# A change to a kernel

A Trainium2 kernel in raw Bass. Each change is traced through the code before it is run; then its result is given, and at the end why.

## The inputs

From the reference program:

~~~python
D_MODEL = 1024
BATCH = 1
SEQ = 256
DEPTH = 2
CHUNK = 64
HEAD_DIM = 64
ROPE_THETA = 10000.0
EPS = 1e-6
A_Q_HEADS = (D_MODEL // 2) // HEAD_DIM
A_KV_HEADS = A_Q_HEADS // 4
A_WINDOW = 128
A_PREV_CHUNKS = A_WINDOW // CHUNK
B_KEY_DIM = 128
B_VAL_DIM = 128
B_HEADS = (D_MODEL // 2) // B_VAL_DIM
B_BLOCK = 32
C_HEADS = D_MODEL // HEAD_DIM
C_PREV_CHUNKS = 8
REL_CLIP = 128
D_FF = 2816
CONV_WIDTH = 3
A_Q_DIM = A_Q_HEADS * HEAD_DIM
A_KV_DIM = A_KV_HEADS * HEAD_DIM
B_QK_DIM = B_HEADS * B_KEY_DIM
B_V_DIM = B_HEADS * B_VAL_DIM
EVEN_IN = A_Q_DIM + 2 * A_KV_DIM + 2 * B_QK_DIM + 2 * B_V_DIM
EVEN_MIX = A_Q_DIM + B_V_DIM
EVEN_SPLITS = (A_Q_DIM,
               A_Q_DIM + A_KV_DIM,
               A_Q_DIM + 2 * A_KV_DIM,
               A_Q_DIM + 2 * A_KV_DIM + B_QK_DIM,
               A_Q_DIM + 2 * A_KV_DIM + 2 * B_QK_DIM,
               A_Q_DIM + 2 * A_KV_DIM + 2 * B_QK_DIM + B_V_DIM)
C_DIM = C_HEADS * HEAD_DIM
ODD_IN = 3 * C_DIM
DEPTH_2 = 1
def setup_inputs(seed=0):
    out = dict(first_inputs(seed))
    for name, value in second_inputs(seed + 1).items():
        if name != "x":
            out[name + "_2"] = value
    return out
def setup_inputs(seed=0):
    import zlib
    import numpy as np
    out = dict(_drawn_inputs(seed))
    spreads = {}
    factors = {'even_sinks': 8.0,
     'hgrn_norm_w': 2.735,
     'ffn_conv_b': 3.299,
     'g_mix_2': 3.317,
     'b_forget_2': 40.728,
     'g_q_moba_2': 8.0,
     'g_k_moba_2': 8.0,
     'g_q_fox_2': 8.0,
     'g_k_fox_2': 8.0,
     'g_q_mem_2': 8.0,
     'g_k_mem_2': 8.0,
     'g_mem_2': 8.0,
     'g_ffn_2': 4.08}
    for name, (base, spread) in spreads.items():
        noise = np.random.default_rng([zlib.crc32(name.encode()), seed]).standard_normal(out[name].shape)
        drawn = base * np.exp(spread * noise) if base else spread * noise
        out[name] = jnp.asarray(drawn.astype(out[name].dtype))
    for name, factor in factors.items():
        out[name] = (out[name] * factor).astype(out[name].dtype)
    return out
~~~

## The kernel

This version passes the check below. Parts that the changes do not touch are left out, as marked.

~~~python
from contextlib import ExitStack
import numpy as np
import concourse.bass as bass
from concourse import mybir
F32 = mybir.dt.float32
F32R = mybir.dt.float32r
U32 = mybir.dt.uint32
ALU = mybir.AluOpType
ACT = mybir.ActivationFunctionType
AX = mybir.AxisListType
P = 128
S = 256
NT = S // P
D = 1024
# ... lines 15 to 17 left out
HD = 64
EPS = 1e-6
MASKED = -3.0e38
CHUNK = 64
BLK = 32
# ... lines 23 to 27 left out
STREAM = [
# ... lines 29 to 33 left out
    ("moba_qk", 8, 1, 1024), ("both_v", 8, 1, 1024), ("fox_qk", 8, 1, 1024), ("mem_q", 8, 1, 512), ("forget", 1, 8, 128),
    ("gates", 24, 8, 128), ("branches", 12, 4, 256), ("merge_out", 8, 1, 1024),
    ("lead2", 6, 4, 256), ("up2", 38, 8, 128), ("down2", 22, 1, 1024),
]
FIRST, COUNT, WIDTH, NK, COLS = {}, {}, [], {}, {}
for _name, _n, _k, _c in STREAM:
    FIRST[_name], COUNT[_name], NK[_name], COLS[_name] = len(WIDTH), _n, _k, _c
    WIDTH += [_k * _c] * _n
UNITS = len(WIDTH)
# ... lines 43 to 47 left out
DIST = {"up0": (1, 0), "up1": (1, 0), "up2": (1, 0), "odd_qk": (7, 1), "odd_out": (7, 1), "lead1": (7, 1),
        "gates": (7, 1), "branches": (7, 1), "merge_out": (7, 1), "lead2": (7, 1)}
STEP, LINE = 16, 128
LO_RING, HI_RING = RAW * UNIT + LINE + STEP, RAW * UNIT + LINE + 7 * STEP
def ring():
# ... lines 53 to 56 left out
    for n in range(UNITS):
        both, last_owner = [], -1
        for i, size in enumerate((HI_RING, LO_RING)):
# ... lines 60 to 63 left out
            rest = STEP * ((7, 0)[i] - DIST.get(names[n], (0, 0))[i]) % LINE
# ... lines 65 to 74 left out
AT, GIVER = ring()
# ... lines 76 to 80 left out
def constants():
    f = np.float32
    tok = np.arange(S, dtype=f)[:, None]
    inv = f(10000.0) ** (-np.arange(0, HD, 2, dtype=f) / f(HD))
    ang = tok * inv[None, :]
    inv2 = f(1.0) / (f(500000.0) ** (np.arange(8, dtype=f) * f(2.0) / f(16)))
    ang2 = tok * inv2[None, :]
    def by_tile(a):
        return a.reshape(NT, P, -1).transpose(1, 0, 2).reshape(P, -1)
    rope_a = np.concatenate([by_tile(np.cos(ang)), by_tile(np.sin(ang)), by_tile(-np.sin(ang))], 1)
    rope_m = np.concatenate([by_tile(np.cos(ang2)), by_tile(np.sin(ang2)), by_tile(-np.sin(ang2))], 1)
    q = np.arange(P)[:, None]
    k = np.arange(S)[None, :]
    def scores_mask(ok):
        return np.concatenate([np.where(ok(q, k[:, :P]), 0, MASKED), np.where(ok(q + P, k), 0, MASKED)], 1)
    window = scores_mask(lambda a, b: (b // CHUNK <= a // CHUNK) & (b // CHUNK >= a // CHUNK - 2))
    causal = scores_mask(lambda a, b: b <= a)
    m, l = np.arange(P)[:, None], np.arange(P)[None, :]
# ... lines 99 to 111 stand in the diff
        return list(w[:, cols].reshape(-1, P, len(cols)))
    def columns(w, cols, width=P):
        return [w[:, cols[c:c + width]].reshape(-1, P, width).transpose(1, 0, 2).reshape(P, -1) for c in range(0, len(cols), width)]
    def by_k(w):
        return [x[:, c:c + UNIT] for x in columns(w, r(w.shape[1]), 256) for c in (0, UNIT)]
    def up(w):
        return by_k(w[:, two[:LEADS * 256]]) + columns(w, two[LEADS * 256:])
    r = np.arange
    heads = np.concatenate([r(HD * x, HD * x + HD) for p in range(4) for x in (p, 4 + p)] + [r(512, 768)])
    two = np.concatenate([np.concatenate([r(P * j, P * j + P), FF + r(P * j, P * j + P)]) for j in range(KF)])
    pairs = np.concatenate([np.concatenate([r(P * j, P * j + P), D + r(P * j, P * j + P)]) for j in range(8)])
    even, odd, w2 = a["even_w_in"][0], a["odd_w_in"][0], a["w_in_2"][0]
    u = rows(even, heads) + columns(even, r(1280, 1792)) + columns(even, r(768, 1280))
    i = even[:, 1792:2304].reshape(4, 2, P, 512).transpose(0, 2, 1, 3).reshape(4, P, UNIT)
    u += list(i) + by_k(even[:, 2304:2816]) + by_k(a["w_mem_kv_2"][0])
    out = rows(a["even_w_out"][0], r(D))
    u += out[4:] + out[:4]
    u += up(a["ffn_w_up"][0]) + rows(a["ffn_w_down"][0], r(D))
    u += rows(odd, r(2048, 3072)) + columns(odd, pairs) + rows(a["odd_w_out"][0], r(D))
    u += up(a["ffn_w_up"][1]) + rows(a["ffn_w_down"][1], r(D))
# ... lines 132 to 138 stand in the diff
    u += rows(a["w_out_2"][0], r(D))
    u += up(np.concatenate([a["w_gate_2"][0], a["w_up_2"][0]], 1)) + rows(a["w_down_2"][0], r(D))
    weights = np.zeros((UNITS, P, UNIT), np.float32)
    for n, x in enumerate(u):
        weights[n, :, :x.shape[1]] = x
    nw = a["norm_w"]
    gains = np.stack([nw[0][0], a["g_mem_2"][0], *nw[0][1:], *nw[1], a["g_mix_2"][0], a["g_ffn_2"][0]])
    conv = np.concatenate([a["ffn_conv_w"], a["ffn_conv_b"][:, None]], 1)
    conv = conv.reshape(2, 4, KF, P).transpose(3, 0, 2, 1).reshape(P, 2 * KF * 4)
    head_gains = np.concatenate([a[x][0] for x in (
# ... lines 149 to 155 stand in the diff
    table[:, :CHUNK, S - CHUNK:] = MASKED
    return {
        "weights": weights, "first_gain": nw[0][0].reshape(KD, P).T, "gains": np.repeat(gains[:, None, :], P, 1), "conv": conv, "head_gains": head_gains, "rows_in": rows_in,
        "lb": lb, "hgrn_w": a["hgrn_norm_w"], "rel": table, "x": a["x"][0], "mem": a["mem_2"][0],
    }
def build(nc, dram, out):
    with ExitStack() as ctx:
        def sb(name, shape, dt=F32, stack=ctx):
            return stack.enter_context(nc.sbuf_tensor(name, [P, *shape], dt))
        sems = {}
        def sem(name):
            sems[name] = ctx.enter_context(nc.semaphore(name))
            return sems[name]
# ... lines 169 to 175 left out
        gain = sb("gain", [2, D])
# ... lines 177 to 186 left out
        causal = sb("causal", [384])
# ... lines 188 to 194 left out
        half = sb("half", [16])
        warm = sb("warm", [8])
        ss = sb("ss", [2, 2, 2])
        ms = sb("ms", [2, 2])
        rstd = sb("rstd", [2, 2])
        hs = sb("hs", [2, 16])
        hm = sb("hm", [2, 16])
        hr = sb("hr", [2, 16])
        top = sb("top", [20, 2])
        neg = sb("neg", [20, 2])
        tot = sb("tot", [20, 2])
# ... lines 206 to 212 stand in the diff
            h_lo = sb("h_lo", [KF, S], F32R, r)
            gate = sb("gate", [24, S], F32, r)
        with ExitStack() as r:
            q_t = sb("q_t0", [4, S], F32, r)
            k_t = sb("k_t0", [S], F32, r)
            qk = sb("qk0", [NT, 640], F32, r)
            rot = sb("rot0", [640], F32, r)
            va = sb("va", [NT, P], F32, r)
            hq = sb("hq", [HB, S], F32, r)
            hf = sb("hf", [HB, S], F32, r)
            hk = sb("hk", [HB, S], F32, r)
# ... lines 224 to 227 left out
            window = sb("window", [384], F32, r)
            keep = sb("keep", [S], F32, r)
# ... lines 230 to 247 left out
        with ExitStack() as r:
# ... lines 249 to 253 left out
            qc = sb("qc", [NT, 512], F32, r)
        ps = ctx.enter_context(nc.psum_tensor("ps", [P, 8, 512], F32))
        state = ([hf[:, 2 * i:2 * i + 2, :].rearrange("p a b -> p (a b)") for i in range(2)]
                 + [hk[:, 2 * i:2 * i + 2, :].rearrange("p a b -> p (a b)") for i in range(2)]
                 + [state_own[:, i].rearrange("p a b -> p (a b)") for i in range(3)])
        state = [s.rearrange("p (h e) -> p h e", h=HB) for s in state]
        m_hi = lo[:, LO_RING - (RAW - FEW) * UNIT:].rearrange("p (k s) -> p k s", s=S)
        m_lo = hi[:, HI_RING - (RAW - FEW) * UNIT:].rearrange("p (k s) -> p k s", s=S)
        def hi_at(n):
            return hi[:, AT[n][0]:AT[n][0] + UNIT]
        def lo_at(n):
            return lo[:, AT[n][1]:AT[n][1] + UNIT]
        def raw_at(n):
# ... lines 267 to 272 stand in the diff
        early_in, const_in, ident_in = sem("early_in"), sem("const_in"), sem("ident_in")
        x_in, x_half_in, mem_in = [sem("x_in0"), sem("x_in1")], sem("x_half_in"), [sem("mem_in0"), sem("mem_in1")]
        gain_in = [sem("gain_in0"), sem("gain_in1")]
        first_gain_in, input_weighed = sem("first_gain_in"), sem("input_weighed")
        bias_in = [sem(f"bias_in{i}") for i in range(4)]
        out_in, half_made = sem("out_in"), sem("half_made")
        hi_done, lo_done = sem("hi_done"), sem("lo_done")
        unit_used = sem("unit_used")
        tile_done = sem("tile_done")
        set_up = sem("set_up")
        scaled_ms, summed_ms, rooted = sem("scaled_ms"), sem("summed_ms"), sem("rooted")
# ... lines 284 to 287 left out
        scored, row_max, maxed, powed = sem("scored"), sem("row_max"), sem("maxed"), sem("powed")
# ... lines 289 to 296 left out
        mk_ready, mk_turned, mk_evac = sem("mk_ready"), sem("mk_turned"), sem("mk_evac")
        dve_sink, act_sink = sem("dve_sink"), sem("act_sink")
        roped, a_turned, a_evac = sem("roped"), sem("a_turned"), sem("a_evac")
        lb_sub, lb_sig, lb_done = sem("lb_sub"), sem("lb_sig"), sem("lb_done")
        qf_evac, f_done, ln_done, cum_done = sem("qf_evac"), sem("f_done"), sem("ln_done"), sem("cum_done")
        exp_done, last_done, exp3_done, dec_done = sem("exp_done"), sem("last_done"), sem("exp3_done"), sem("dec_done")
        hv_evac, gated = sem("hv_evac"), sem("gated")
        kend_turned, kend_evac, st_made, st_evac = sem("kend_turned"), sem("kend_evac"), sem("st_made"), sem("st_evac")
        kv_made, stated, o_made, hgrn_out = sem("kv_made"), sem("stated"), sem("o_made"), sem("hgrn_out")
        q_evac, k_evac, v_evac = (sem(x) for x in ("q_evac", "k_evac", "v_evac"))
        m_evac, v2_evac, f_evac, c_evac = sem("m_evac"), sem("v2_evac"), sem("f_evac"), sem("c_evac")
# ... lines 308 to 314 stand in the diff
        block = ctx.enter_context(nc.Block())
        ATT = {"a": (0, 8, HD), "c": (8, 16, HD), "m": (24, 8, HD), "f": (32, 8, HD), "x": (40, 4, P)}
        COLUMN = {"a": 0, "c": 0, "m": 0, "f": 8, "x": 16}
        def third_heads(k):
            n = 2 * k
            return [("m", n), ("m", n + 1)] if n < 8 else [("f", n - 8), ("f", n - 7)] if n < 16 else [("x", n - 16), ("x", n - 15)]
        def branch_y(part, b):
            if b == 2:
                return (h_hi, h_lo)[part][:, 16:20, :]
            return y_br[:, b, part]
        FEATURE_MAJOR = (3, 6, 8)
# ... lines 326 to 348 left out
        def scaled_count(a):
            return a + 1 - ATT["c"][0]
# ... lines 351 to 365 left out
        def _(sp):
            def gain_load(g):
                if g >= 3:
                    sp.wait_ge(weighed, half_count(g - 2, 1, 1))
                sp.dma_start(gain[:, g % 2, :], dram["gains"][g]).then_inc(gain_in[g % 2], 16)
            def bias_load(hh):
                if hh < 4:
                    sp.wait_ge(unit_used, last("down0"))
                else:
                    sp.wait_ge(row_max, ATT["c"][0] + hh - 3)
                sp.dma_start(bias[:, hh % 4, :], dram["rel"][hh]).then_inc(bias_in[hh % 4], 16)
            BIAS_AT = {last("down0") + RAW + 1: range(4)}
            for j in range(1, 7):
                BIAS_AT[FIRST["odd_qk"] + 2 * j + RAW + 2] = (2 * j + 2, 2 * j + 3)
            loads = [
                (rope_a[:, :, :, :].rearrange("p a t f -> p (a t f)"), dram["c_rope_a"]),
                (rows_in[:, :], dram["rows_in"].partition_broadcast(P)),
                (lb_in[:, :], dram["lb"]),
                (keep[:, :], dram["c_keep"]),
                (window[:, :], dram["c_window"]), (block_causal, dram["c_block"]),
                (hw[:, :], dram["hgrn_w"].partition_broadcast(P)),
                (head_gain[:, :], dram["head_gains"].partition_broadcast(P)),
# ... lines 388 to 397 stand in the diff
            for n in range(UNITS):
                if n == 1:
                    sp.dma_start(first_gain[:, :], dram["first_gain"]).then_inc(first_gain_in, 16)
                if n == 2:
                    sp.dma_start(h[:, 1, :], dram["x"][P:S, :]).then_inc(x_in[1], 16)
                if n == FEW:
                    gain_load(1)
                    for t in range(NT):
                        sp.dma_start(mem_x[:, t, :], dram["mem"][t * P:(t + 1) * P, :]).then_inc(mem_in[t], 16)
                for g in GAIN_AT.get(n, ()):
                    gain_load(g)
                if n >= FEW:
                    if GIVER[n] >= 0:
                        sp.wait_ge(unit_used, GIVER[n] + 1)
                    for dst, src in loads[2 * (n - FEW):2 * (n - FEW) + 2]:
# ... lines 413 to 418 stand in the diff
            for c in range(2):
                sp.wait_ge(resid, 20 + 2 + c + 1)
                sp.dma_start(out[P:S, 512 * c:512 * c + 512], h[:, 1, 512 * c:512 * c + 512]).then_inc(out_in, 16)
            sp.wait_ge(out_in, 48)
        @block.gpsimd
        def _(pool):
            pool.memset(half[:, :], -0.5).then_inc(set_up, 1)
            def root(*gains):
                for t in range(NT):
                    for g in gains:
                        n = norm_count(g, t)
                        if n == 1:
                            pool.wait_ge(set_up, 1)
                        if g < 2:
                            pool.wait_ge(squared, 2 * n)
                            pool.tensor_scalar(ms[:, g % 2, t:t + 1], ss[:, g % 2, t, 0:1], ss[:, g % 2, t, 1:2], EPS, ALU.add, ALU.add).then_inc(scaled_ms, 1)
# ... lines 435 to 438 left out
            def head_roots(i, nh, d):
                pool.wait_ge(head_sum, i + 1)
                pool.tensor_scalar(hm[:, i % 2, :nh], hs[:, i % 2, :nh], 1.0 / d, EPS, ALU.mult, ALU.add).then_inc(head_ms, 1)
# ... lines 442 to 453 left out
            pool.wait_ge(turned, 4)
            pool.wait_ge(gain_in[1], 16)
            for t in range(NT):
                pool.wait_ge(mem_in[t], 16)
                for c in range(2):
                    cols = slice(512 * c, 512 * c + 512)
                    pool.tensor_tensor(xhat[:, t, cols], mem_x[:, t, cols], gain[:, 1, cols], ALU.mult).then_inc(weighed, 1)
            root(1)
            pool.wait_ge(exp_done, 2)
            pool.wait_ge(key_made, 1)
            pool.wait_ge(qf_evac, 4)
            pool.tensor_tensor(whole(hd), whole(hk), whole(hd), ALU.mult).then_inc(dec_done, 1)
            pool.tensor_tensor(whole(hq), whole(hq), whole(he), ALU.mult).then_inc(dec_done, 1)
            pool.wait_ge(const_in, 16 * 8)
            pool.wait_ge(hg_evac, 1)
            for t in range(NT):
                pool.tensor_tensor(hg[:, t, :], hg[:, t, :], hw[:, :], ALU.mult).then_inc(gated, 1)
            for i in range(2):
                head_roots(i, 4, P)
            root(2, 3)
            low(0)
            root(4, 5)
            root(6, 7)
            low(1)
            root(8, 9)
            for i in (4, 5, 6, 7):
# ... lines 480 to 485 stand in the diff
        def _(act):
            done = [0]
            def round_unit(n):
                w = WIDTH[n]
                act.wait_ge(raw_in[n % RAW], 16 * (n // RAW + 1))
                act.activation(hi_at(n)[:, :w], raw_at(n)[:, :w], ACT.Copy).then_inc(hi_done, 1)
            def units(upto):
                while done[0] < upto:
                    round_unit(done[0])
                    done[0] += 1
# ... lines 496 to 504 left out
            def square_tokens(g, t, src, *waits):
                square(g, t, [src[:, t, 0:512], src[:, t, 512:D]], waits)
            def square_sum(g, t, p):
                square_tokens(g, t, h, (resid, 4 * p + 2 * t + 1), (resid, 4 * p + 2 * t + 2))
            def turned_hi(stage, base, dst, tiles=(0, 1)):
                for t in tiles:
                    for kh in range(2):
                        act.wait_ge(turned, turns_before(stage) + 2 * t + kh + 1)
                        act.activation(token_half(dst, kh, t), split4(bank(base + 2 * t + kh)), ACT.Copy).then_inc(y_hi_done, 1)
# ... lines 514 to 524 left out
            def head_square(i, src, nh, d):
                if i >= 2:
                    act.wait_ge(head_sum, i - 1)
                act.activation(head_junk(i)[:, :nh * d].rearrange("p (a b) -> p a b", a=nh), src, ACT.Square).then_inc(head_sq, 1)
            def exps(stage, hh):
                a, col = ATT[stage][0] + hh, COLUMN[stage] + hh
# ... lines 531 to 533 left out
                for t in range(NT):
                    c = slice(256 * t, 256 * t + 256) if stage == "x" else slice(P * t, P + 256 * t)
                    src = ps[:, a % 2, c] if stage == "x" else sc[:, a % 2, c]
                    e = act.activation(pr[:, a % 2, c], src, ACT.Exp, bias=neg[:, col, t:t + 1], accum_out=tot[:, col, t:t + 1])
                e.then_inc(powed, 1)
            def scale_probs(stage, hh):
                a, col = ATT[stage][0] + hh, COLUMN[stage] + hh
                act.wait_ge(sums_inverted, scaled_count(a))
                for t in range(NT):
                    c = slice(S * t, S * t + S) if stage == "x" else slice(P * t, P + S * t)
# ... lines 544 to 605 left out
            for t in range(NT):
                act.wait_ge(rooted, norm_count(1, t))
                for c in range(2):
                    act.wait_ge(weighed, half_count(1, t, c))
                    cols = slice(512 * c, 512 * c + 512)
# ... lines 611 to 645 left out
            def fill_copy(p):
                act.wait_ge(unit_used, FIRST["fill"] + 2 * p + 2)
                dst = (hg, mk, mv)[p // 2][:, :, 256 * (p % 2):256 * (p % 2) + 256]
                act.activation(dst, bank(6).rearrange("p (t c) -> p t c", t=NT), ACT.Copy).then_inc(fill_evac, 1)
# ... lines 650 to 679 left out
            def out_hi(e):
                act.wait_ge(mixed, ATT["c"][0] + 4 * e + 4)
# ... lines 682 to 725 left out
            for t in range(NT):
                act.activation(qc[:, t, :], bank(2 * t), ACT.Copy).then_inc(c_evac, 1)
            units(last("mem_q") + 4)
            for t in range(NT):
                act.wait_ge(head_sum, 7 + t)
                act.wait_ge(c_evac, t + 1)
                head_square(8 + t, qc[:, t, :].rearrange("p (a b) -> p a b", a=4), 4, P)
            def gate_copy(u):
                act.wait_ge(unit_used, FIRST["gates"] + 2 * u + 2)
                act.activation(gate[:, 2 * u:2 * u + 2, :].rearrange("p a b -> p (a b)"), bank(6 + u % 2), ACT.Copy).then_inc(gate_evac, 1)
            def heads_copy(first, n, dst, q_tiles, base):
                for b in range(n):
                    kh, t = b % 2, b // 2
                    act.wait_ge(heads_turned, first + b + 1)
                    act.activation(token_half(dst, kh, t), split4(bank(base + b)), ACT.Copy,
# ... lines 741 to 746 left out
            units(FIRST["gates"] + 6)
            heads_copy(4, 4, qkf_t, 4, 2)
            gate_copy(1)
            for k in range(10):
                units(FIRST["gates"] + 2 * k + 8)
                for stage, hh in third_heads(k):
                    exps(stage, hh)
                if k == 0:
                    for t in range(NT):
                        act.wait_ge(heads_turned, 8 + t + 1)
                        act.activation(qc_t[:, :, t * P:(t + 1) * P], split4(bank(4 + t)), ACT.Copy, scale=P ** -0.5).then_inc(heads_evac, 1)
                if k == 1:
                    act.wait_ge(forget, 1)
# ... lines 760 to 791 left out
            assert done[0] == UNITS
        @block.tensor
        def _(pe):
            def wait_unit(n):
                pe.wait_ge(lo_done, n + 1)
            def tokens_unit(name, n, t, base, y, splits, lo_last=False, y_lo_at=None):
                yh, yl = y
                k, tok = n - FIRST[name], slice(t * P, (t + 1) * P)
                for i, (x, w) in enumerate(((yh, hi_at), (yl, hi_at), (yh, lo_at)) if lo_last else ((yh, hi_at), (yh, lo_at), (yl, hi_at))):
# ... lines 801 to 804 left out
                    for half_, (c0, cw) in enumerate(splits):
# ... lines 806 to 808 left out
            def last_unit(y):
                n, k = UNITS - 1, COUNT["down2"] - 1
# ... lines 811 to 815 left out
            def tokens_by(name, base, y, splits=((0, 512), (512, 512)), entry=None, stage=None, before_last=lambda: None, needs=None, turn_next=lambda: None):
# ... lines 817 to 819 left out
                def by_tile(first, count, leads, is_tail):
# ... lines 821 to 835 left out
                    for n in range(first, first + count):
# ... lines 837 to 841 left out
                        if n == UNITS - 1:
# ... lines 843 to 863 left out
            def features_of(n, outs, y, nk=KD, cols=P, stage=None):
                pe.wait_ge(lo_done, n + 1)
                yh, yl = y
                for f, dst in enumerate(outs):
                    for k in range(nk):
                        if stage is not None and k % 4 == 0:
                            pe.wait_ge(y_lo_done, 4 * stage + 3 + k // 4)
                        at = slice(k * cols + f * P, k * cols + (f + 1) * P)
                        for w, x, first, final in ((hi_at, yh, True, False), (hi_at, yl, False, False), (lo_at, yh, False, True)):
                            mm = pe.matmul(dst, w(n)[:, at], x(k), start=first and k == 0, stop=final and k == nk - 1)
                return mm
            def features_pair(n, dst):
                pe.wait_ge(lo_done, n + 1)
                for k in range(KD):
                    at = slice(k * P, (k + 1) * P)
                    pe.matmul(dst, hi_at(n)[:, at], y_both[:, :, k, :], start=k == 0, stop=False)
                    mm = pe.matmul(dst[:, 0:S], lo_at(n)[:, at], y_hi[:, k, :], start=False, stop=k == KD - 1)
# ... lines 881 to 883 left out
            def turn(stage, src, base, t, ready, count):
                for kh in range(2):
                    pe.wait_ge(ready, 2 * count - 1 + kh if ready is normed else count)
                    for kk in range(4):
                        mm = pe.transpose(ps[:, base + 2 * t + kh, kk * P:(kk + 1) * P],
                                          src[:, t, (4 * kh + kk) * P:(4 * kh + kk + 1) * P], ident[:, :])
# ... lines 890 to 900 left out
            def turn_heads(src, t, c0, b, signal, n=4):
                for kk in range(n):
                    mm = pe.transpose(ps[:, b, kk * P:(kk + 1) * P], src[:, t, c0 + kk * P:c0 + (kk + 1) * P], ident[:, :])
                mm.then_inc(signal, 1)
            def operands(stage, hh):
                if stage == "a":
                    g, p = hh // 4, hh % 4
                    r = slice(64 * g, 64 * g + 64)
# ... lines 909 to 911 left out
                r = slice(64 * (hh % 2), 64 * (hh % 2) + 64)
                if stage == "c":
                    return q1_t[r, hh // 2, :], k1_t[r, hh // 2, :], lambda kt: v1[:, kt, hh * HD:(hh + 1) * HD]
                tile = qkm_t if stage == "m" else qkf_t
                off = 0 if stage == "m" else 512
                return tile[r, hh // 2, :], tile[r, 4 + hh // 2, :], lambda kt: v2[:, kt, off + hh * HD:off + (hh + 1) * HD]
            def place(hh, t):
                return ps[:, 4 + t, hh * HD:(hh + 1) * HD]
            def scores(stage, hh):
                a = ATT[stage][0] + hh
                q, k, _ = operands(stage, hh)
                if a >= 2:
                    pe.wait_ge(powed if stage == "x" and hh >= 2 else row_max, a - 1)
                for t in range(NT):
# ... lines 926 to 935 stand in the diff
                if stage == "a":
                    pe.wait_ge(powed, a + 1)
                else:
                    pe.wait_ge(probs_scaled, scaled_count(a))
                if a >= 2:
                    pe.wait_ge(probs_copied, a - 1)
                for i in range(4 if stage == "x" else 3):
                    to = (0, 2, 1, 3)[i] if stage == "x" else i
                    mm = pe.transpose(ps[:, 2 + a % 2, to * P:(to + 1) * P], pr[:, a % 2, i * P:(i + 1) * P], ident[:, :])
                mm.then_inc(probs_turned, 1)
            def mix(hh):
# ... lines 947 to 954 left out
            def mix_pair(stage, p):
                a = ATT[stage][0] + 2 * p
                pe.wait_ge(probs_copied, a + 2)
                dst = mixed_bank(p)[:, p % 2, :]
                for kt in range(NT):
                    for i in range(2):
                        _, _, v = operands(stage, 2 * p + i)
                        mm = pe.matmul(dst[HD * i:HD * i + HD, kt * P:S], v(kt), pt[:, (a + i) % 2, S * kt:S * kt + (S, P)[kt]],
# ... lines 963 to 965 left out
            def mix_memory(hh):
                a = ATT["x"][0] + hh
# ... lines 968 to 1006 left out
            def fill(first, a, b):
                for i, k in ((first + step // KD, step % KD) for step in range(a, b)):
# ... lines 1009 to 1012 left out
                    n, c = FIRST["fill"] + 2 * p + k // 4, slice(256 * (k % 4), 256 * (k % 4) + 256)
# ... lines 1014 to 1020 left out
            def kv(b):
                if b:
                    pe.wait_ge(stated, b)
                r = slice(BLK * (b % 4), BLK * (b % 4) + BLK)
# ... lines 1025 to 1028 left out
            def hgrn(t):
                for hh in range(HB):
                    cols = slice(hh * P, (hh + 1) * P)
# ... lines 1032 to 1039 left out
            def even_part(u, t):
                n, k, tok = FIRST["even_out"] + u, (u + 4) % 8, slice(t * P, (t + 1) * P)
# ... lines 1042 to 1057 left out
            for t in range(NT):
                tok = slice(t * P, (t + 1) * P)
# ... lines 1060 to 1089 left out
            pe.wait_ge(row_max, 8)
# ... lines 1091 to 1111 left out
            def feed_forward(layer, stage, base, turn_next=lambda: None):
                up = FIRST[f"lead{layer}"]
                def lead(t):
                    tok = slice(t * P, (t + 1) * P)
                    for j in range(LEADS):
                        for half_ in range(2):
# ... lines 1118 to 1127 left out
                            for i, (x, w) in enumerate(order):
# ... lines 1129 to 1132 left out
                                for kk in range(4):
                                    k, c = 4 * half_ + kk, slice(256 * kk, 256 * kk + 256)
# ... lines 1135 to 1178 left out
            def out_part(k, t):
                n, tok = FIRST["odd_out"] + k, slice(t * P, (t + 1) * P)
# ... lines 1181 to 1215 left out
            pe.wait_ge(row_max, ATT["c"][0] + 16)
# ... lines 1217 to 1231 left out
            def gate_unit(u):
                if u >= 2:
                    pe.wait_ge(gate_evac, u - 1)
                for f in range(2):
                    n = FIRST["gates"] + 2 * u + f
                    features_of(n, [ps[:, 6 + u % 2, f * S:(f + 1) * S]], of_tiles(Y)).then_inc(unit_used, 1)
            pe.wait_ge(v2_evac, 2)
            n = FIRST["forget"]
# ... lines 1240 to 1242 left out
            for b in range(4):
                pe.wait_ge(m_ready, b // 2 + 1)
                turn_heads(qkm, b // 2, 512 * (b % 2), 2 + b, heads_turned)
            gate_unit(0)
            pe.wait_ge(heads_evac, 4)
            for b in range(4):
                pe.wait_ge(f_ready, b // 2 + 1)
                turn_heads(qkf, b // 2, 512 * (b % 2), 2 + b, heads_turned)
            gate_unit(1)
            pe.wait_ge(heads_evac, 8)
            pe.wait_ge(z_done, 1)
            def turn_pairs(k):
                for stage, hh in third_heads(k):
                    turn_probs(stage, hh)
            def mix_heads(heads):
                for stage, hh in heads:
                    if stage == "x":
                        mix_memory(hh)
# ... lines 1261 to 1268 stand in the diff
                    for t in range(NT):
                        pe.wait_ge(c_ready, t + 1)
                        turn_heads(qc, t, 0, 4 + t, heads_turned)
                if k == 2:
                    pe.wait_ge(heads_evac, 10)
                if k:
                    turn_pairs(k - 1)
                if k in (6, 8):
                    pe.wait_ge(br_lo, k // 2 - 2)
                if k >= 2:
# ... lines 1279 to 1301 left out
        def _(dve):
# ... lines 1303 to 1311 left out
            def link(ins):
                links[0] += 1
                ins.then_inc(dve_link, 1)
# ... lines 1315 to 1317 left out
            def weigh(g, t, halves, order=(0, 1), waits=None):
                if t == 0:
                    gain_wait(g)
                for i, c in enumerate(order):
                    if waits is not None:
                        dve.wait_ge(*waits[i])
                    cols = slice(512 * c, 512 * c + 512)
                    dve.tensor_tensor(xhat[:, t, cols], halves[c], gain[:, g % 2, cols], ALU.mult).then_inc(weighed, 1)
            def norm(g, r, t, src):
                if r == 1:
                    dve.wait_ge(turned, 2 * t + 2)
                weigh(g, t, [src[:, t, 0:512], src[:, t, 512:D]])
                scale(g, t)
            def scale(g, t):
                dve.wait_ge(rooted, norm_count(g, t))
                for c in range(2):
                    dve.wait_ge(weighed, half_count(g, t, c))
                    cols = slice(512 * c, 512 * c + 512)
                    dve.tensor_scalar(xhat[:, t, cols], xhat[:, t, cols], rstd[:, g % 2, t:t + 1], None, ALU.mult).then_inc(normed, 1)
            def turned_lo(stage, base, dst, dst_hi, tiles=(0, 1)):
                for t in tiles:
                    for kh in range(2):
                        dve.wait_ge(y_hi_done, 4 * stage + 2 * t + kh + 1)
                        dve.tensor_tensor(token_half(dst, kh, t), split4(bank(base + 2 * t + kh)),
                                          token_half(dst_hi, kh, t).bitcast(F32), ALU.subtract).then_inc(y_lo_done, 1)
            def mean_square(g, t):
                dve.wait_ge(squared, 2 * norm_count(g, t))
                dve.tensor_scalar(ms[:, g % 2, t:t + 1], ss[:, g % 2, t, 0:1], ss[:, g % 2, t, 1:2], EPS, ALU.add, ALU.add).then_inc(summed_ms, 1)
            def weigh_product(g, t, base, *ready):
                weigh(g, t, [bank(base[t]), bank(base[t] + 1)], (1, 0), [ready, (squared, 2 * norm_count(g, t) - 1)])
            def add_product(g, p, t):
# ... lines 1349 to 1351 left out
                for c in range(2):
                    cols = slice(512 * c, 512 * c + 512)
                    dve.scalar_tensor_tensor(h[:, t, cols], xhat[:, t, cols], rstd[:, g % 2, t:t + 1], h[:, t, cols],
                                             ALU.mult, ALU.add).then_inc(resid, 1)
# ... lines 1356 to 1374 left out
            def add_residual(name, base, t):
                for c in range(2):
# ... lines 1377 to 1380 left out
                    cols = slice(512 * c, 512 * c + 512)
                    dve.tensor_tensor(h[:, t, cols], bank(base + 2 * t + c), h[:, t, cols], ALU.add).then_inc(resid, 1)
                dve.wait_ge(resid, 4 * (4 + (name == "down2")) + 2 * t + 2)
            def head_sums(i, nh, d):
                dve.wait_ge(head_sq, i + 1)
                dve.tensor_reduce(hs[:, i % 2, :nh], head_junk(i)[:, :nh * d].rearrange("p (a b) -> p a b", a=nh),
                                  AX.X, ALU.add).then_inc(head_sum, 1)
            def head_scale(i, out_, src, nh, d):
                dve.wait_ge(head_root, i + 1)
                link(dve.tensor_tensor(out_, src, hr[:, i % 2, :nh].rearrange("p (a b) -> p a b", b=1).to_broadcast([P, nh, d]), ALU.mult))
            def head_gains(out_, nh, d, off):
                g = head_gain[:, off:off + d].rearrange("p (a b) -> p a b", a=1).to_broadcast([P, nh, d])
                return dve.tensor_tensor(out_, out_, g, ALU.mult)
            def heads_view(ap, d):
                return ap.rearrange("p (a b) -> p a b", b=d)
            def scores_max(stage, hh):
                a, col = ATT[stage][0] + hh, COLUMN[stage] + hh
                dve.wait_ge(scored, a + 1)
                if a >= 2:
                    dve.wait_ge(powed, a - 1)
                if stage == "x":
                    dve.tensor_reduce(top[:, col, :], ps[:, a % 2, :].rearrange("p (t k) -> p t k", t=NT), AX.X, ALU.max).then_inc(row_max, 1)
# ... lines 1403 to 1411 stand in the diff
                        ins = dve.tensor_tensor_reduce(sc[:, a % 2, c], ps[:, a % 2, c], add, 1.0, init, ALU.add, ALU.max,
                                                       top[:, col, t:t + 1])
                    ins.then_inc(row_max, 1)
                dve.wait_ge(row_max, a + 1)
                dve.tensor_scalar(neg[:, col, :], top[:, col, :], -1.0, None, ALU.mult).then_inc(maxed, 1)
            def probs_copy(stage, hh):
                a = ATT[stage][0] + hh
                n = 512 if stage == "x" else 384
                dve.wait_ge(probs_turned, a + 1)
                if a >= 2:
                    dve.wait_ge(mixed, a - 1)
# ... lines 1423 to 1430 left out
            def sums_inverse(stage, hh):
                a, col = ATT[stage][0] + hh, COLUMN[stage] + hh
                dve.wait_ge(powed, a + 1)
                dve.reciprocal(rec[:, col, :], tot[:, col, :]).then_inc(sums_inverted, 1)
            def feed_forward(layer):
# ... lines 1436 to 1440 left out
                for j in range(KF):
                    x, v = (up_place(j, 0), up_place(j, 1)) if j < LEADS else (pr[:, j % 2, 0:S], pr[:, j % 2, S:])
                    if j >= LEADS:
                        p = pr[:, j % 2, :].rearrange("p (a b) -> p a b", a=2)
                        dve.wait_ge(low_part, sums(layer, j))
                        dve.tensor_tensor(p, both_parts(j, 0), p, ALU.add).then_inc(summed, 1)
                        dve.wait_ge(summed, sums(layer, j))
                        units(up + ahead(j) - 1)
                    if layer < 2:
                        c = sc[:, j % 2, :S]
                        dve.wait_ge(conv_begun, J0 + j + 1)
                        link(dve.scalar_tensor_tensor(c[:, 1:S], x[:, 0:S - 1], conv[:, layer, j, 1:2], c[:, 1:S], ALU.mult, ALU.add))
                        dve.scalar_tensor_tensor(c[:, 2:S], x[:, 0:S - 2], conv[:, layer, j, 0:1], c[:, 2:S],
                                                 ALU.mult, ALU.add).then_inc(conv_done, 1)
# ... lines 1455 to 1468 left out
            def scale_input(t):
                dve.wait_ge(x_in[t], 16)
                dve.wait_ge(rooted, norm_count(0, t))
                for c in range(2):
                    cols = slice(512 * c, 512 * c + 512)
# ... lines 1474 to 1503 left out
            dve.tensor_scalar(lb[:, 1, :], lb[:, 0, :], -1.0, 1.0, ALU.mult, ALU.add).then_inc(lb_done, 1)
            dve.wait_ge(unit_used, last("even_a"))
            for t in range(NT):
# ... lines 1507 to 1515 left out
                dve.tensor_tensor(qk[:, t, :], qk[:, t, :], rot[:, :], ALU.add).then_inc(roped, 1)
# ... lines 1517 to 1521 left out
            for hh in range(HB):
                ins = dve.tensor_scalar(hf[:, hh, :], hf[:, hh, :], lb[:, 1, hh:hh + 1], lb[:, 0, hh:hh + 1], ALU.mult, ALU.add)
            ins.then_inc(affine, 1)
# ... lines 1525 to 1527 left out
            for hh in range(HB):
                ins = dve.tensor_tensor_scan(hc[:, hh, :], keep[:, :], hf[:, hh, :], 0.0, ALU.mult, ALU.add)
            ins.then_inc(cum_done, 1)
            dve.wait_ge(cum_done, 1)
            blocks = whole(hc).rearrange("p (n l) -> p n l", l=BLK)
            dve.tensor_tensor(whole(hf).rearrange("p (n l) -> p n l", l=BLK), blocks[:, :, BLK - 1:BLK].to_broadcast([P, HB * NBLK, BLK]),
                              blocks, ALU.subtract).then_inc(last_done, 1)
            units(FIRST["even_i"] + 3)
            dve.wait_ge(exp_done, 2)
            dve.wait_ge(exp3_done, 1)
            dve.tensor_tensor(whole(hc), whole(hk), whole(hf), ALU.mult).then_inc(dec_done, 1)
            units(FIRST["fill"] + 2)
            dve.wait_ge(unit_used, last("even_i"))
            for t in range(NT):
                dve.tensor_copy(hv[:, t, :], bank(4 + t)).then_inc(hv_evac, 1)
            mask = block_causal.rearrange("p (a b) -> p a b", a=1).to_broadcast([P, HB, P])
            dve.wait_ge(set_up, 3)
            dve.wait_ge(const_in, 16 * 8)
            for t in range(NT):
                dve.wait_ge(st_made, t + 1)
                dve.copy_predicated(s_t[:, t, :, :], mask, split4(bank(2 + t))).then_inc(st_evac, 1)
            decay = whole(he).rearrange("p (h n l) -> p h n l", h=HB, l=BLK)
            dve.wait_ge(dec_done, 3)
            def new_state(b):
                dve.wait_ge(kv_made, b + 1)
                kv = split4(bank(7))
                if b == 0:
                    dve.tensor_copy(state[0], kv).then_inc(stated, 1)
                    return
                dve.wait_ge(stated, b)
                for hh in range(HB):
                    ins = dve.scalar_tensor_tensor(state[b][:, hh, :], state[b - 1][:, hh, :], decay[:, hh, b, BLK - 1:BLK],
                                                   kv[:, hh, :], ALU.mult, ALU.add)
                ins.then_inc(stated, 1)
# ... lines 1562 to 1570 left out
            for hh in range(8):
# ... lines 1572 to 1582 left out
                if hh == 7:
                    even_lo(1, 0, 1)
                    dve.wait_ge(maxed, 8)
                    dve.tensor_tensor(snk, neg[:, 0:8, :], rows_in[:, 0:8].rearrange("p (a b) -> p a b", b=1).to_broadcast([P, 8, 2]),
                                      ALU.add).then_inc(dve_sink, 1)
# ... lines 1588 to 1592 left out
            link(dve.tensor_tensor(tot[:, 0:8, :], tot[:, 0:8, :], esnk, ALU.add))
# ... lines 1594 to 1645 left out
            for t in range(NT):
# ... lines 1647 to 1659 left out
                dve.tensor_tensor(x1, w[0], w[1], ALU.add)
                dve.tensor_tensor(x2, w[2], w[3], ALU.add).then_inc(m_ready, 1)
# ... lines 1662 to 1671 left out
            units(FIRST["forget"] + 1)
            for t in range(NT):
# ... lines 1674 to 1677 left out
                units(FIRST["gates"] + t + 1)
            dve.wait_ge(unit_used, FIRST["forget"] + 1)
            link(dve.tensor_scalar(fz[:, 0, :], ps[:, 1, 0:S], lb_in[:, 8:9], None, ALU.add))
            dve.scalar_tensor_tensor(fz[:, 1, :], fz[:, 0, :], -1.0, fz[:, 0, :], ALU.mult, ALU.max).then_inc(forget, 1)
            dve.tensor_scalar(fz[:, 4, :], fz[:, 0, :], -1.0, 0.0, ALU.mult, ALU.max).then_inc(z_done, 1)
# ... lines 1683 to 1685 left out
            for t in range(NT):
                v = heads_view(qc[:, t, :], P)
                head_scale(8 + t, v, v, 4, P)
                head_gains(v, 4, P, 256).then_inc(c_ready, 1)
            def branch_lo(i):
                rows = slice(2 * (i % 2), 2 * (i % 2) + 2)
# ... lines 1692 to 1694 left out
            units(FIRST["gates"] + 6)
            for k in range(10):
# ... lines 1697 to 1702 left out
                units(FIRST["gates"] + 2 * k + 7)
                for stage, hh in now:
                    sums_inverse(stage, hh)
                units(FIRST["gates"] + 2 * k + 8)
                if k in (4, 6, 8):
                    branch_lo(k // 2 - 2)
                if k == 2:
                    dve.wait_ge(forget_l, 1)
                    dve.wait_ge(z_done, 1)
                    dve.tensor_tensor(nlf, fz[:, 4, :], fz[:, 3, :], ALU.add).then_inc(nlf_ready, 1)
                    dve.wait_ge(nlf_ready, 1)
                    dve.tensor_tensor_scan(ncum[:, :], ones[:, :], nlf, 0.0, ALU.mult, ALU.add).then_inc(ncum_done, 1)
# ... lines 1715 to 1722 left out
            for u in range(6):
# ... lines 1724 to 1731 left out
                src = two_banks(2 * c)
                g = gate[:, 8 * b + 4 * c:8 * b + 4 * c + 4, :].rearrange("p a b -> p (a b)")
                m = m_sum[:, 4 * c:4 * c + 4, :].rearrange("p a b -> p (a b)")
                if b == 0:
                    dve.tensor_tensor(m, src, g, ALU.mult).then_inc(br_used, 1)
                else:
                    dve.tensor_tensor(g, src, g, ALU.mult).then_inc(br_used, 1)
                    dve.wait_ge(br_used, u + 1)
                    dve.tensor_tensor(m, m, g, ALU.add).then_inc(br_sum, 1)
# ... lines 1741 to 1759 left out
            assert done[0] == UNITS
_OUT = (1, S, D)
def kernel(**inputs):
# ... lines 1763 to 1765 left out
    arrays = {**lay_out({k: np.asarray(v) for k, v in inputs.items()}), **constants()}
    arrays = {k: np.ascontiguousarray(v) for k, v in arrays.items()}
    dram = {k: nc.dram_tensor(f"in_{k}", v.shape, mybir.dt.from_np(v.dtype), kind="ExternalInput").ap() for k, v in arrays.items()}
    out = nc.dram_tensor("out", (S, D), F32, kind="ExternalOutput").ap()
    build(nc, dram, out)
    got = run_bass_kernel_spmd(nc, [{f"in_{k}": v for k, v in arrays.items()}], core_ids=[0])
    return got.results[0]["out"].reshape(_OUT)
~~~

## The check

Each version is built for the chip and then run in the instruction-level simulator with its race detector on. The run must end, and the outputs must be finite and agree with the reference within bounds. A version can fail by a data race, a semaphore race, a deadlock, NaN or inf, wrong values, a read of memory that it has not written, or a refusal by the build. The simulator fills memory that was never written with NaN and refuses most reads of bytes that still belong to an earlier tile. The race detector takes semaphore waits and drains, with what follows from them, as order. Queue order serves between TensorE's matmuls and transposes, except in the row-tile case below; on another engine it does not order a compute instruction's write after an earlier compute instruction's read, whatever the distance. It also counts as data races, when nothing orders them, two engines on one PSUM bank and 32-partition quadrant, reads included; two matmuls from different row tiles of one tiling mode into one bank and quadrant; and two Pool instructions in which different Q7 cores both read or both write the same 16 partitions, the cores being counted from each operand's start partition. A wait on an engine's compute instruction covers its earlier compute instructions. Most reads of SBUF or PSUM bytes last written under another tensor's name are refused, padding included.

## Change 1, to the kernel above

~~~diff
--- before.py
+++ after.py
@@ -99,13 +99,10 @@
     block_causal = ((m // BLK == l // BLK) & (m <= l)).astype(np.uint32)
     keep = np.ones((P, S), f)
     keep[:, ::BLK] = 0
-    pick = np.zeros((P, 8, P), f)
-    for h in range(8):
-        pick[h, h], pick[64 + h, h] = 1, 1
     return {
         "c_ident": np.eye(P, dtype=f), "c_rope_a": rope_a.astype(f), "c_rope_m": rope_m.astype(f),
         "c_window": window.astype(f), "c_causal": causal.astype(f), "c_block": block_causal,
-        "c_keep": keep, "c_pick": pick.reshape(P, 8 * P),
+        "c_keep": keep,
     }
 def lay_out(a):
     def rows(w, cols):
@@ -132,7 +129,7 @@
     u += rows(w2, r(1024)) + rows(w2, np.concatenate([r(1024, 1536), r(2560, 3072)]))
     u += rows(w2, r(1536, 2560)) + rows(w2, r(3080, 3592))
     forget = np.zeros((D, P), np.float32)
-    forget[:, 0:8] = forget[:, 64:72] = w2[:, 3072:3080]
+    forget[:, 0:8] = w2[:, 3072:3080]
     u += columns(forget, r(P)) + columns(w2, 3592 + r(3072))
     for name in ("w_br_moba_2", "w_br_fox_2", "w_br_mem_2"):
         u += columns(a[name][0], r(1024), 256)
@@ -149,7 +146,7 @@
         "g_q_moba_2", "g_k_moba_2", "g_q_fox_2", "g_k_fox_2", "g_q_mem_2", "g_k_mem_2")])[None]
     rows_in = a["even_sinks"]
     forget_b = np.zeros((P, 1), np.float32)
-    forget_b[0:8, 0] = forget_b[64:72, 0] = a["b_forget_2"][0]
+    forget_b[0:8, 0] = a["b_forget_2"][0]
     lb = np.concatenate([a["hgrn_lb_logits"].reshape(2, HB, P).transpose(2, 0, 1).reshape(P, 2 * HB), forget_b], 1)
     table = np.pad(a["odd_rel_bias"][0][:, ::-1], ((0, 0), (127, 128)), mode="edge")
     table = np.stack([table[:, P - 1 - q:P - 1 - q + S] for q in range(P)], 1)
@@ -206,7 +203,7 @@
         rec = sb("rec", [20, 2])
         snk, esnk = top[:, 8:16, :], tot[:, 8:16, :]
         ncum = sb("ncum", [S])
-        pick = sb("pick", [8, P])
+        ncum_low = sb("ncum_low", [4, S])
         first_gain = sb("first_gain", [KD])
         with ExitStack() as r:
             h_hi = sb("h_hi", [KF, S], F32R, r)
@@ -267,6 +264,10 @@
             return raw[:, AT[n][1]:AT[n][1] + UNIT]
         fz = gate[:, 17:22, :]
         nlf = gate[:, 22, :]
+        ncum_high = gain[:, 1, :].rearrange("p (a b) -> p a b", b=S)
+        ncum_kept = nc.dram_tensor("ncum_kept", (8, S), F32, kind="Internal").ap()
+        ncum_rows = [ncum_low[:, i, :] for i in range(4)] + [ncum_high[:, i, :] for i in range(4)]
+        fox_mask = qc[:, :, 0:384]
         qc_t = xhat[:, 0, :].rearrange("p (a b) -> p a b", a=4)
         m_sum = xhat[:, :, :].rearrange("p t n -> p (t n)").rearrange("p (k s) -> p k s", s=S)
         raw_in = [sem(f"raw_in{i}") for i in range(RAW)]
@@ -308,7 +309,9 @@
         m_ready, f_ready, c_ready, nlf_ready = sem("m_ready"), sem("f_ready"), sem("c_ready"), sem("nlf_ready")
         forget, forget_e, forget_l = sem("forget"), sem("forget_e"), sem("forget_l")
         heads_turned, heads_evac = sem("heads_turned"), sem("heads_evac")
-        k_copied, ncum_done, z_done = sem("k_copied"), sem("ncum_done"), sem("z_done")
+        ncum_done, z_done = sem("ncum_done"), sem("z_done")
+        ncum_in, fox_masked = sem("ncum_in"), sem("fox_masked")
+        ncum_out = sem("ncum_out")
         gate_evac, gate_sig = sem("gate_evac"), sem("gate_sig")
         br_hi, br_lo, br_used = sem("br_hi"), sem("br_lo"), sem("br_used")
         br_sum, merged_hi, merged_lo = sem("br_sum"), sem("merged_hi"), sem("merged_lo")
@@ -388,10 +391,10 @@
                 (conv[:, :, :, :].rearrange("p a b c -> p (a b c)"), dram["conv"]),
                 (causal[:, :], dram["c_causal"]),
                 (rope_m[:, :, :, :].rearrange("p a t f -> p (a t f)"), dram["c_rope_m"]),
-                (pick[:, :, :].rearrange("p a b -> p (a b)"), dram["c_pick"]),
             ]
             GAIN_AT = {FIRST["fill"] + 4: (2, 3), FIRST["up0"] + 10: (4, 5), FIRST["odd_qk"] + 4: (6, 7), FIRST["up1"] + 10: (8, 9),
                        FIRST["both_v"] + 6: (10,)}
+            NCUM_AT = next(n for n in range(UNITS) if GIVER[n] >= FIRST["gates"] + 9)
             sp.dma_start(h[:, 0, 0:512], dram["x"][0:P, 0:512]).then_inc(x_half_in, 16)
             sp.dma_start(h[:, 0, 512:D], dram["x"][0:P, 512:D]).then_inc(x_in[0], 16)
             sp.dma_start(ident[:, :], dram["c_ident"]).then_inc(ident_in, 16)
@@ -413,6 +416,13 @@
                         sp.dma_start(dst, src).then_inc(early_in if n < FEW + 2 else const_in, 16)
                 for hh in BIAS_AT.get(n, ()):
                     bias_load(hh)
+                if n == NCUM_AT:
+                    sp.wait_ge(ncum_done, 1)
+                    sp.dma_start(ncum_kept, ncum[0:8, :]).then_inc(ncum_out, 16)
+                    sp.wait_ge(ncum_out, 16)
+                    for i, dst in enumerate((ncum_low, ncum_high)):
+                        src = ncum_kept[4 * i:4 * i + 4, :].rearrange("a b -> (a b)").partition_broadcast(P)
+                        sp.dma_start(dst[:, :, :].rearrange("p a b -> p (a b)"), src).then_inc(ncum_in, 16)
                 sp.dma_start(raw_at(n)[:, :WIDTH[n]], dram["weights"][n][:, :WIDTH[n]]).then_inc(raw_in[n % RAW], 16)
             sp.wait_ge(resid, 20 + 2)
             sp.dma_start(out[0:P, :], h[:, 0, :]).then_inc(out_in, 16)
@@ -480,6 +490,15 @@
                 head_roots(i, 16, HD)
             for i in (8, 9):
                 head_roots(i, 4, P)
+            pool.wait_ge(heads_turned, 10)
+            pool.wait_ge(ncum_in, 16 * 2)
+            for hh in range(8):
+                if hh >= 2:
+                    pool.wait_ge(row_max, ATT["f"][0] + hh - 1)
+                for t in range(NT):
+                    c = slice(P * t, P + S * t)
+                    ins = pool.tensor_tensor(fox_mask[:, hh % 2, c], causal[:, c], ncum_rows[hh][:, :P + P * t], ALU.add)
+                ins.then_inc(fox_masked, 1)
             root(10)
             low(2)
         @block.scalar
@@ -926,10 +945,7 @@
                     n = S if stage == "x" else P * (t + 1)
                     c0 = S * t if stage == "x" else P * t
                     dst = ps[:, a % 2, c0:c0 + n]
-                    mm = pe.matmul(dst, q[:, t * P:(t + 1) * P], k[:, :n], start=True, stop=stage != "f")
-                    if stage == "f":
-                        r = slice(64 * (hh % 2), 64 * (hh % 2) + 64)
-                        mm = pe.matmul(dst, pick[r, hh, :], ncum[r, :n], start=False, stop=True)
+                    mm = pe.matmul(dst, q[:, t * P:(t + 1) * P], k[:, :n], start=True, stop=True)
                 mm.then_inc(scored, 1)
             def turn_probs(stage, hh):
                 a = ATT[stage][0] + hh
@@ -1261,8 +1277,6 @@
                     elif hh % 2 == 0:
                         mix_pair(stage, hh // 2)
             for k in range(10):
-                if k == 4:
-                    pe.wait_ge(ncum_done, 1)
                 for stage, hh in third_heads(k):
                     scores(stage, hh)
                 if k == 0:
@@ -1403,9 +1417,11 @@
                 else:
                     if stage == "c":
                         dve.wait_ge(bias_in[hh % 4], 16 * (hh // 4 + 1))
+                    if stage == "f":
+                        dve.wait_ge(fox_masked, hh + 1)
                     for t in range(NT):
                         c = slice(P * t, P + S * t)
-                        add = {"a": window[:, c], "m": causal[:, c], "f": causal[:, c]}.get(stage)
+                        add = {"a": window[:, c], "m": causal[:, c], "f": fox_mask[:, hh % 2, c]}.get(stage)
                         if stage == "c":
                             add = bias[:, hh % 4, (P if t == 0 else 0):S]
                         init = rows_in[:, hh:hh + 1] if stage == "a" else MASKED
~~~

### Trace

1. Hunks in order.
- `constants`: `pick` and `c_pick` go.
- `lay_out`: the forget weight and bias are kept in columns and rows 0:8 only.
- SBUF: `pick` [8, P] becomes `ncum_low` [4, S], both 4096 bytes per partition.
- Views: `ncum_high` on `gain[:, 1]`, DRAM `ncum_kept` (8, S), `ncum_rows`, and `fox_mask` on `qc[:, :, 0:384]`.
- Semaphores: `k_copied` out; `ncum_in`, `fox_masked`, `ncum_out` in.
- SP: the `pick` entry leaves `loads`, `NCUM_AT` is added, and so are one store and two broadcast loads.
- Pool: eight mask builds before `root(10)`.
- PE: the second matmul of stage "f" and the wait on `ncum_done` go.
- DVE: `scores_max` waits on `fox_masked` and adds `fox_mask`.

2. Forget rows. `ncum` partition p holds head p for p in 0..7. The store takes `ncum[0:8, :]`, so rows 64:72 have no printed reader once the `pick` matmul is gone. Heads 0..3 go to `ncum_low` and 4..7 to `ncum_high`, and `ncum_rows` lists them in that order. The values match the old product `pick[r, hh] * ncum[r]`, which added row hh to every query partition.

3. Does `ncum_high` overwrite a live gain? Slot 1 last holds gain 9, and gain 10 goes to slot 0. DVE computes `ncum` at k = 2 of the third loop, after its weighing with gain 9, and `sp.wait_ge(ncum_done, 1)` covers DVE's earlier instructions. The slot is free.

4. DRAM round trip. The load reads what an earlier DMA wrote. The Trainium skill's DMA page says one queue does not order two such DMAs and only the full completion count does. `sp.wait_ge(ncum_out, 16)` stands between them. Pool waits for `ncum_in` 32, the sum of both loads, so no partial count can meet it.

5. `fox_mask` on `qc`. The last reader of `qc` as a query tile is `turn_heads(qc, t, 0, 4 + t, heads_turned)` at k = 0. The signals total 4 + 4 + 2 = 10, and Pool waits for 10. DVE's and ACT's earlier uses precede `c_ready`, hence those transposes. Slots alternate by hh % 2. For hh = 2 Pool waits for `row_max` 32 + 1 = 33, which is the maximum of fox head 0 (a = 32, count 33). For hh = 7 it waits for 38, which is head 5. Slot reuse is ordered. The overlay lines beside `qc` are left out, so other tensors on those bytes cannot be checked in full.

6. Operands. Pool reads `causal`, `ncum_low` and `gain`, and writes `qc`, all in SBUF. Shapes for t = 0 are c = 0:128 with 128 keys, and for t = 1, c = 128:384 with 256 keys. DVE now has one PSUM input and one SBUF input, which is legal.

7. PE. With the second matmul gone, `stop=True` closes each score at once. The removed wait was `ncum_done` at k = 4; its only printed purpose was the read of `ncum`. DVE now reaches `ncum` through `fox_masked`, hence `ncum_in`.

8. Does SP stall at `NCUM_AT`? DVE signals `ncum_done` after `units(FIRST["gates"] + 12)`, so twelve gates units must be loaded first. `NCUM_AT` is the first n whose giver is at least gates + 9. The value of `RAW` and the body of `ring` are left out, so the exact unit is not settled here.

9. The removed `loads` entry. How many DMAs increment `const_in`? Counted from the printed list before the change: `rope_a`, `rows_in`, `lb_in`, `keep`, `window`, `block_causal`, `hw`, `head_gain`, `conv`, `causal`, `rope_m`, `pick`. That is 12. The numbered lines run from 381 to the diff's 388 with no gap, so none is hidden.
- They are issued by `for dst, src in loads[2 * (n - FEW):2 * (n - FEW) + 2]` with `.then_inc(early_in if n < FEW + 2 else const_in, 16)`.
- n = FEW takes entries 0, 1 and n = FEW + 1 takes 2, 3: four on `early_in`.
- n = FEW + 2 to FEW + 5 take entries 4 to 11: eight on `const_in`, total 128.

10. After the change the list has 11 entries. The trip n = FEW + 5 slices entries 10:12 and finds only `rope_m`. `const_in` gets seven increments: `window`, `block_causal`, `hw`, `head_gain`, `conv`, `causal`, `rope_m`. The final value is 7 * 16 = 112.

11. Who waits for more? Pool has `pool.wait_ge(const_in, 16 * 8)` before `pool.tensor_tensor(hg[:, t, :], hg[:, t, :], hw[:, :], ALU.mult)`. DVE has `dve.wait_ge(const_in, 16 * 8)` before `dve.copy_predicated(s_t...)`. Neither line is in a hunk. Both need 128.

12. Could another increment fill the gap? Every DRAM array has a load on its own semaphore or a place in `loads`: `ident` on `ident_in`, `first_gain` on `first_gain_in`, gains on `gain_in`, `rel` on `bias_in`, x and mem on theirs, weights on `raw_in`. The new loads use `ncum_out` and `ncum_in`. The old count of eight met the old wait exactly, so no further source is implied.

13. Consequence. DVE stops before `st_evac`, so the HGRN states, `stated`, `resid` and the output stores never follow. Pool stops before `gated` and `head_roots(0, ...)`. SP blocks in turn on `unit_used`. Nothing can release 112 to 128.

14. Weighing. The round trip, the reuse of `qc` and the mask order are closed by waits, apart from the unseen overlay and the unseen ring value. The missing sixteen on `const_in` is certain on every schedule and is met in the first layer, long before any fox code runs. Pool and DVE are expected to wait there for ever, which would show as a deadlock.

Verdict before the run: it deadlocks (chance of passing: 3 in 100).

### Result

The version deadlocked.

~~~text
DeadlockException: Deadlock detected!
simulate(): machine quiescent with 52 timeline(s) still parked — deadlock:
  core 0 I-10189: parked on SemWait { wait: SyncWait { sync_type: semaphore, id: 111, ant_name: Some("const_in"), wait_mode: sem_ge_imm, wait_value: Some(128), wait_reg: None }, receive_overhead_ns: 11 }
  core 0 I-1211: parked on SemWait { wait: SyncWait { sync_type: semaphore, id: 151, ant_name: Some("maxed"), wait_mode: sem_ge_imm, wait_value: Some(1), wait_reg: None }, receive_overhead_ns: 8 }
  core 0 I-123: parked on SemWait { wait: SyncWait { sync_type: semaphore, id: 130, ant_name: Some("unit_used"), wait_mode: sem_ge_imm, wait_value: Some(21), wait_reg: None }, receive_overhead_ns: 0 }
[cut]
~~~

## Trying a fix

Steps 9 to 13 found this. The parked `const_in` wait of 128 is the unchanged `16 * 8`, against seven increments, 112. The `maxed` 1 and `unit_used` 21 waits are likely downstream. Both printed waits must ask for seven; restoring the `pick` load would undo the change.

~~~diff
--- before.py
+++ after.py
@@ -475,5 +475,5 @@
             pool.tensor_tensor(whole(hd), whole(hk), whole(hd), ALU.mult).then_inc(dec_done, 1)
             pool.tensor_tensor(whole(hq), whole(hq), whole(he), ALU.mult).then_inc(dec_done, 1)
-            pool.wait_ge(const_in, 16 * 8)
+            pool.wait_ge(const_in, 16 * 7)
             pool.wait_ge(hg_evac, 1)
             for t in range(NT):
@@ -1559,5 +1559,5 @@
             mask = block_causal.rearrange("p (a b) -> p a b", a=1).to_broadcast([P, HB, P])
             dve.wait_ge(set_up, 3)
-            dve.wait_ge(const_in, 16 * 8)
+            dve.wait_ge(const_in, 16 * 7)
             for t in range(NT):
                 dve.wait_ge(st_made, t + 1)
~~~

Seven loads reach exactly 112, so each wait still means that every constant has landed, `causal` for the Pool masks included. No space changes. The first fault may hide others: a left-out wait for 128, the place of `NCUM_AT` against `ncum_done`, or another tensor on the bytes of `fox_mask`. None is visible in the printed lines, so passing is more likely than not. Chance of passing: 72 in 100.

The patched version passed the check.

The pass confirms that seven increments satisfy both waits and that the fox code behind them runs clean in the simulator; the patched version was not run on a chip. The patch cures the fault. It keeps the whole change, adds no order and gives up nothing, and 112 is still the full total. The two hunks were tested together, but the count shows that each is needed: either wait left at 128 could never be met. The try called the `maxed` and `unit_used` waits likely downstream. The pass bears this out, since changing only the two `const_in` counts released them.

## Why change 1 failed

The deciding rule is the code's arithmetic: a wait must not exceed what all increments can give. Before the change the removed load supplied the last sixteen, so the total met both waits exactly. A chip would hang too: each DMA here adds 16, and the Trainium skill's page on debugging hangs lists unsatisfiable semaphore waits as a cause. A chip was not run.

The trace in hindsight. The forecast before the first run was right. Steps 9 to 11 decided it, and they hold on a recount.

Steps 5 and 8 rested on left-out lines, the overlay beside `qc` and the body of `ring`. The failing run stopped before the fox code, so it settles neither. The patched version keeps that code unchanged and passed, which settles both for the check: the `qc` reuse raised no race and the load order at `NCUM_AT` did not stall.

To carry over. When a change removes a DMA from a list whose loads share one semaphore, recount the increments by running the slicing loop and compare the total with every wait on that semaphore, including waits outside the diff.
